# A change to a kernel

A Trainium2 kernel in Tile for eight cores. Each change is traced through the code before it is run; then its result is given, and at the end why.

## The inputs

From the reference program:

~~~python
D_MODEL = 2048
BATCH = 1
SEQ = 256
DEPTH = 1
SWA_Q_HEADS = 16
SWA_KV_HEADS = 2
SWA_HEAD_DIM = 64
SWA_WINDOW = 128
GDN_HEADS = 4
GDN_HEAD_DIM = 128
GDN_CONV = 4
GDN_CHUNK = 64
N_MEM = 256
XA_HEADS = 4
XA_HEAD_DIM = 128
D_FF = 4 * D_MODEL
N_BRANCH = 3
RMS_EPS = 1e-6
L2_EPS = 1e-6
SWA_Q_W = SWA_Q_HEADS * SWA_HEAD_DIM
SWA_KV_W = SWA_KV_HEADS * SWA_HEAD_DIM
GDN_W = GDN_HEADS * GDN_HEAD_DIM
XA_W = XA_HEADS * XA_HEAD_DIM
IN_SPLITS = (SWA_Q_W, SWA_KV_W, SWA_KV_W, 3 * GDN_W, GDN_HEADS, GDN_HEADS, GDN_W, XA_W, N_BRANCH * D_MODEL)
IN_WIDTH = sum(IN_SPLITS)
kernel_name = 'hybrid_swa_sink_gdn_memxattn_relu2_block'
_drawn_inputs = setup_float32
def setup_float32(seed: int = 0) -> dict:
    key = jax.random.key(0)
    ks = jax.random.split(key, 20)
    f32 = jnp.float32
    L, D = DEPTH, D_MODEL
    def nrm(k, shape, scale):
        return jax.random.normal(k, shape, f32) * scale
    x = nrm(ks[0], (BATCH, SEQ, D), 1.0)
    mem = nrm(ks[1], (BATCH, N_MEM, D), 1.0)
    g_mix = 1.0 + nrm(ks[2], (L, D), 0.02)
    w_in = nrm(ks[3], (L, D, IN_WIDTH), D ** -0.5)
    sinks = nrm(ks[4], (L, SWA_Q_HEADS), 0.5)
    conv_w = nrm(ks[5], (L, GDN_CONV, 3 * GDN_W), GDN_CONV ** -0.5)
    a_log = jnp.log(jax.random.uniform(ks[6], (L, GDN_HEADS), f32, 1.0, 16.0))
    dt = jnp.exp(jax.random.uniform(ks[7], (L, GDN_HEADS), f32, math.log(1e-3), math.log(1e-1)))
    dt_bias = dt + jnp.log(-jnp.expm1(-dt))
    gdn_norm_w = 1.0 + nrm(ks[8], (L, GDN_HEAD_DIM), 0.02)
    g_mem = 1.0 + nrm(ks[9], (L, D), 0.02)
    w_mem_kv = nrm(ks[10], (L, D, 2 * XA_W), D ** -0.5)
    w_swa_up = nrm(ks[11], (L, SWA_Q_W, D), SWA_Q_W ** -0.5)
    w_gdn_up = nrm(ks[12], (L, GDN_W, D), GDN_W ** -0.5)
    w_xa_up = nrm(ks[13], (L, XA_W, D), XA_W ** -0.5)
    w_out = nrm(ks[14], (L, D, D), D ** -0.5)
    g_mlp = 1.0 + nrm(ks[15], (L, D), 0.02)
    w_mlp_in = nrm(ks[16], (L, D, D_FF), D ** -0.5)
    w_mlp_out = nrm(ks[17], (L, D_FF, D), D_FF ** -0.5)
    g_final = 1.0 + nrm(ks[18], (D,), 0.02)
    return {'x': x, 'mem': mem, 'g_mix': g_mix, 'w_in': w_in, 'sinks': sinks, 'conv_w': conv_w,
            'a_log': a_log, 'dt_bias': dt_bias, 'gdn_norm_w': gdn_norm_w, 'g_mem': g_mem,
            'w_mem_kv': w_mem_kv, 'w_swa_up': w_swa_up, 'w_gdn_up': w_gdn_up, 'w_xa_up': w_xa_up,
            'w_out': w_out, 'g_mlp': g_mlp, 'w_mlp_in': w_mlp_in, 'w_mlp_out': w_mlp_out,
            'g_final': g_final}
def setup_float32(seed=0):
    import zlib
    import numpy as np
    out = dict(_drawn_inputs(seed))
    spreads = {}
    factors = {'g_mix': 4.746,
     'sinks': 200.0,
     'gdn_norm_w': 23.003,
     'g_mem': 36.314,
     'g_mlp': 13.191,
     'g_final': 22.861}
    for name, (base, spread) in spreads.items():
        noise = np.random.default_rng([zlib.crc32(name.encode()), seed]).standard_normal(out[name].shape)
        drawn = base * np.exp(spread * noise) if base else spread * noise
        out[name] = __import__('jax').numpy.asarray(drawn.astype(out[name].dtype))
    for name, factor in factors.items():
        out[name] = (out[name] * factor).astype(out[name].dtype)
    return out
def setup_inputs():
    return {k: jnp.asarray(v).astype(jnp.bfloat16) for k, v in setup_float32(0).items()}
~~~

## The kernel

This version passes the check below. Parts that the changes do not touch are left out, as marked.

~~~python
import numpy as np
import ml_dtypes
import concourse.bass as bass
from concourse import mybir
from concourse.kernels.custom_comms.mesh import tile_mesh_einops_device
BF = mybir.dt.bfloat16
F32 = mybir.dt.float32
F32R = mybir.dt.float32r
OP = mybir.AluOpType
AF = mybir.ActivationFunctionType
GROUPS = [list(range(8))]
EPS = 1e-6
# ... lines 13 to 16 left out
def _consts():
    i = np.arange(128)
    part, free = i[:, None], i[None, :]
    ident = (part == free)
# ... lines 21 to 30 left out
def kernel(tc, ins, outs):
    nc = tc.nc
    V, S, T, G, Y = nc.vector, nc.scalar, nc.tensor, nc.gpsimd, nc.sync
    pid = nc.partition_id()
    j2, hh, g4, i4 = pid // 2, pid % 2, pid // 4, pid % 4
# ... lines 36 to 44 left out
    with es:
        P0 = es.enter_context(tc.sbuf_pool(name="persist", bufs=1))
        PW = es.enter_context(tc.sbuf_pool(name="wide", bufs=NW))
        pt_cm = tc.sbuf_pool(name="temps", bufs=1)
        PT = pt_cm.__enter__()
        PS = es.enter_context(tc.psum_pool(name="psum", bufs=1))
        def ps_mm(shape, name):
            return PS.tile(shape, F32, name=name, tag="mm", bufs=4)
        def ps_g(shape, name, dt=F32):
            return PS.tile(shape, dt, name=name, tag="g", bufs=2)
        def ps_t(shape, name, dt=BF):
            return PS.tile(shape, dt, name=name, tag="t", bufs=2)
        def wide(name, dt=BF):
            n = 4096 if dt == BF else 2048
            return PW.tile([128, n], dt, name=name, tag="w8")
        def act(o, i, f, **kw):
            return S.activation(o, i, f, **kw)
# ... lines 62 to 66 left out
        def bulk(o, i):
            d = Y.dma_start(out=o, in_=i)
            if len(bulk_q) >= DEPTH:
                tc.add_manual_dep(d.ins, bulk_q[-DEPTH].ins.name, DEP, reason="bounded loads in flight")
            bulk_q.append(d)
            return d
        def pk(n, w=128):
            return pack[:, 128 * n:128 * n + w]
        ident = P0.tile([128, 128], BF, name="ident")
# ... lines 76 to 80 left out
        S.dma_start(out=vrow[0:16], in_=ins["g_mix"][0].rearrange("(k p) -> k p", p=128))
        S.dma_start(out=ident[:], in_=ident_d[:, :])
        Y.dma_start(out=xt[1], in_=ins["x"][0, 128:256])
        wg = wide("wg")[:].rearrange("p (k n) -> p k n", k=16)
        gcol = 1280 + i4 * 512 + g4 * 256 + ((i4 + 1) // 4) * 8
        for c in range(2):
            bulk(wg[:, 8 * c:8 * c + 8], w_in[:, 8 * c:8 * c + 8, bass.ds(gcol, 256)])
        S.preload_act_table_set("natural_log_exp_and_others")
        for m in range(3):
            G.dma_start(out=vrow2[4 * m:4 * m + 4], in_=ins["conv_w"][0, :, bass.ds(512 * m + j2 * 128, 128)])
        G.dma_start(out=vrow2[12:13], in_=ins["gdn_norm_w"][0:1])
        G.dma_start(out=vrow2[13:15], in_=ins["g_mlp"][0, bass.ds(pid * 256, 256)].rearrange("(k p) -> k p", p=128))
        adt = P0.tile([128, 2], BF, name="adt")
        G.dma_start(out=adt[:, 0:1], in_=ins["a_log"][0:1, bass.ds(j2, 1)].broadcast_to([128, 1]))
        G.dma_start(out=adt[:, 1:2], in_=ins["dt_bias"][0:1, bass.ds(j2, 1)].broadcast_to([128, 1]))
        sinkb = P0.tile([128, 2], BF, name="sinkb")
        G.dma_start(out=sinkb[:], in_=ins["sinks"][0:1, bass.ds(pid * 2, 2)].broadcast_to([128, 2]))
        gmem = P0.tile([128, 16], BF, name="gmem")
        G.dma_start(out=gmem[:], in_=ins["g_mem"][0].rearrange("(p k) -> p k", k=16))
        wab = P0.tile([128, 16, 8], BF, name="wab")
        Y.dma_start(out=wab[:], in_=w_in[:, :, 2816:2824])
        pack = P0.tile([128, 7 * 128 + 384], BF, name="pack")
        Y.dma_start(out=pack[:], in_=pack_d[:, :])
        mt_w = wide("mt")
        mt = [mt_w[:, 2048 * h:2048 * h + 2048] for h in range(2)]
        for h in range(2):
            bulk(mt[h], ins["mem"][0, 128 * h:128 * h + 128])
        wx = wide("wx")[:].rearrange("p (a k n) -> p a k n", a=2, k=16)
        wkv8, wqc = wx[:, 0], wx[:, 1]
        wgate0 = wide("wgate0")[:].rearrange("p (k n) -> p k n", k=16)
        def load_gate(b, t):
            return [bulk(t[:, 8 * c:8 * c + 8], w_in[:, 8 * c:8 * c + 8, bass.ds(3848 + 2048 * b + pid * 256, 256)])
                    for c in range(2)]
        load_gate(0, wgate0)
        bulk(wkv8, ins["w_mem_kv"][0].rearrange("(p k) n -> p k n", k=16))
        ws = wide("ws")[:].rearrange("p (a k n) -> p a k n", a=2, k=16)
        wsq, wskv = ws[:, 0], ws[:, 1]
        gs = PT.tile([128, 8, 132], BF, name="gs")
        G.memset(gs[:], 0.0)
        onesf = P0.tile([128, 128], F32, name="onesf")
        G.memset(onesf[:], 1.0)
        onesr = P0.tile([128, 128], F32R, name="onesr")
        G.tensor_copy(onesr[:], onesf[:])
        identf = P0.tile([128, 128], F32, name="identf")
        G.tensor_copy(identf[:], ident[:])
        upf = P0.tile([128, 128], F32, name="upf")
        G.tensor_copy(upf[:], pk(0))
        upr = P0.tile([128, 128], F32R, name="upr")
        G.tensor_copy(upr[:], pk(0))
        identr = P0.tile([128, 128], F32R, name="identr")
        G.tensor_copy(identr[:], ident[:])
        epsc = P0.tile([128, 2], F32, name="epsc")
        V.memset(epsc[:, 0:1], EPS)
        V.memset(epsc[:, 1:2], 4 * EPS)
        hmask = P0.tile([128, 2], F32, name="hmask")
        V.memset(hmask[:], 0.0)
        V.memset(hmask[:, bass.ds(hh, 1)], 1.0)
        ss = P0.tile([128, 4], F32, name="ss")
        rs = P0.tile([128, 4], F32, name="rs")
        ssm = P0.tile([128, 4], F32, name="ssm")
        kvr = wide("kvr", F32)[:].rearrange("p (r f) -> p r f", r=8)
        junk, junk2 = [kvr.rearrange("p r f -> p (r f)")[:, 1024 * i:1024 * i + 1024].bitcast(BF) for i in range(2)]
        def rstd(o, i, n):
            act(o, i, AF.Ln, scale=1.0 / n, bias=epsc[:, 0:1])
            act(o, o, AF.Exp, scale=-0.5)
        rbc = P0.tile([128, 2, 256], F32, name="rbc")
        vec = P0.tile([128, 48], F32, name="vec")
        xg = wide("xg")[:].rearrange("p (k n) -> p k n", k=16)
        xr = [wide(f"xr{q}", F32R)[:].rearrange("p (k n) -> p k n", k=8) for q in range(2)]
        def rowbcast(which, scale):
            p = ps_t([128, 2, 128], f"prb{which}", F32)
            d = P0.tile([128, 2, 128], F32R, name=f"diag{which}")
            for h in range(2):
                V.tensor_scalar(d[:, h], identf[:], scale[:, h:h + 1], None, OP.mult)
                T.matmul(p[:, h], onesr[:], d[:, h], start=True, stop=True)
            V.tensor_copy(rbc[:, which], p[:].rearrange("p h f -> p (h f)"))
        mt_t = {}
        wkvf = wide("wkvf", F32R)[:].rearrange("p (k n) -> p k n", k=16)
        wqcf = wide("wqcf", F32R)[:].rearrange("p (k n) -> p k n", k=16)
        mr = [wide(f"mr{q}", F32R)[:].rearrange("p (k n) -> p k n", k=8) for q in range(2)]
        ET = mybir.EngineType
        with tc.manual_schedule(engines={ET.PE, ET.DVE, ET.Activation}):
            warm = P0.tile([128, 512], BF, name="warm")
            V.memset(warm[:], 0.0)
            pwarm = ps_g([128, 512], "pwarm")
            for n in range(8):
                T.matmul(pwarm[:], warm[:, 0:128], warm[:], start=True, stop=True)
            vps = ps_t([128, 48], "vps", BF)
            T.transpose(vps[:, 0:16], vrow[:], ident[0:16, 0:16])
            V.tensor_copy(vec[:, 0:16], vps[:, 0:16])
            act(junk, xt[0], AF.Square, accum_out=ss[:, 0:1])
            act(junk, xt[1], AF.Square, accum_out=ss[:, 1:2])
            rstd(rs[:, 0:2], ss[:, 0:2], 2048)
            xtp = []
            for h in range(2):
                for q in range(2):
                    p = PS.tile([128, 8, 128], BF, name=f"xtp{h}{q}", tag="mm", bufs=4)
                    for k in range(8):
                        T.transpose(p[:, k], xt[h][:, 128 * (8 * q + k):128 * (8 * q + k) + 128], ident[:])
                    V.tensor_tensor(xg[:, 8 * q:8 * q + 8, 128 * h:128 * h + 128], p[:],
                                    vec[:, 8 * q:8 * q + 8].unsqueeze(2).broadcast_to([128, 8, 128]), OP.mult)
                    last_act = S.copy(xr[q][:, :, 128 * h:128 * h + 128], p[:])
            for c in range(4):
                act(junk[:, 0:1024], mt[c // 2][:, 1024 * (c % 2):1024 * (c % 2) + 1024], AF.Square, accum_out=ssm[:, c:c + 1])
            pg = [ps_g([128, 256], f"pg{hl}") for hl in range(2)]
            for q in range(2):
                for hl in range(2):
                    for k in range(8 * q, 8 * q + 8):
                        last_pg = T.matmul(pg[hl][:], wg[:, k, 128 * hl:128 * hl + 128], xg[:, k], start=k == 0, stop=k == 15)
            rowbcast(0, rs[:, 0:2])
            for hl in range(2):
                V.tensor_tensor(gs[:, 2 * hl, 3:131], pg[hl][:, 0:128], rbc[:, 0, 0:128], OP.mult)
                V.tensor_tensor(gs[:, 2 * hl + 1, 0:131], pg[hl][:, 125:256], rbc[:, 0, 125:256], OP.mult)
            last_dve = V.tensor_copy(gs[:, 4:8], gs[:, 0:4])
            vps2 = ps_t([128, 48], "vps2", BF)
            last_pe = T.transpose(vps2[:, 0:15], vrow2[0:15], ident[0:15, 0:15])
# ... lines 197 to 199 left out
        exchange(gr[:], gs[:], "a2a", rearrange="R p S f -> S p R f")
        wgate = [wgate0] + [wide(f"wgate{b}")[:].rearrange("p (k n) -> p k n", k=16) for b in range(1, 3)]
        d = bulk(wqc, w_in[:, :, bass.ds(3336 + j2 * 128, 128)])
        tc.add_manual_dep(d.ins, last_dve.ins.name, DEP, reason="behind the exchange")
        bulk(wsq, w_in[:, :, bass.ds(pid * 128, 128)])
        bulk(wskv[:, :, 0:64], w_in[:, :, bass.ds(1024 + g4 * 64, 64)])
        bulk(wskv[:, :, 64:128], w_in[:, :, bass.ds(1152 + g4 * 64, 64)])
        load_gate(1, wgate[1])
        load_gate(2, wgate[2])
        xo = P0.tile([128, 2, 256], BF, name="xo")
        for h in range(2):
            G.dma_start(out=xo[:, h], in_=ins["x"][0, 128 * h:128 * h + 128, bass.ds(pid * 256, 256)])
        wup = wide("wup")[:].rearrange("p (k n) -> p k n", k=16)
        kv = lambda n: ins[n][0].rearrange("(k p) n -> p k n", p=128)
        bulk(wup[:, 0:8], kv("w_swa_up")[:, :, bass.ds(pid * 256, 256)])
        bulk(wup[:, 12:16], kv("w_xa_up")[:, :, bass.ds(pid * 256, 256)])
        bulk(wup[:, 8:12], kv("w_gdn_up")[:, :, bass.ds(pid * 256, 256)])
        wout = wide("wout")[:].rearrange("p (k n) -> p k n", k=16)
        for c in range(2):
            bulk(wout[:, 8 * c:8 * c + 8], kv("w_out")[:, 8 * c:8 * c + 8, bass.ds(pid * 256, 256)])
        gf = P0.tile([128, 256], BF, name="gf")
        Y.dma_start(out=gf[:], in_=ins["g_final"][bass.ds(pid * 256, 256)].unsqueeze(0).broadcast_to([128, 256]))
        pool_anchor = [x for x in nc.cur_bb.bb.instructions if x.engine == ET.Pool][-1]
        with tc.issue_after(pool_anchor):
            for wd, wsrc, gv in ((wkvf, wkv8, gmem), (wqcf, wqc, vec)):
# ... lines 225 to 261 stand in the diff
        for h in range(2):
            for k in range(16):
                if h + k == 0:
                    with tc.issue_after(last_pe.ins):
                        T.matmul(pab[:, h], xg[:, k, 128 * h:128 * h + 128], wab[:, k], start=True, stop=False)
                else:
                    T.matmul(pab[:, h], xg[:, k, 128 * h:128 * h + 128], wab[:, k], start=k == 0, stop=k == 15)
        mtp = []
        for q in range(2):
            for h in range(2):
                p = PS.tile([128, 8, 128], BF, name=f"mtp{h}{q}", tag="mm", bufs=4)
                for k in range(8):
                    T.transpose(p[:, k], mt[h][:, 8 * q + k::16], ident[:])
                mtp.append(p)
        def mem_copy(q, eng, hs):
            for h in hs:
                for e in range(2):
                    eng(mr[q][:, 4 * e:4 * e + 4, 128 * h:128 * h + 128], mtp[2 * q + h][:, 4 * e:4 * e + 4])
        abs_ = PT.tile([128, 2, 8], F32, name="abs_")
        for h in range(2):
            V.tensor_scalar(abs_[:, h], pab[:, h], rs[:, h:h + 1], None, OP.mult)
        ab = PT.tile([128, 2], F32, name="ab")
        abf = abs_[:].rearrange("p h c -> p (h c)")
        V.tensor_copy(ab[:, 0:1], abf[:, bass.ds(hh * 8 + j2, 1)])
        V.tensor_copy(ab[:, 1:2], abf[:, bass.ds(hh * 8 + j2 + 4, 1)])
# ... lines 287 to 289 left out
        V.tensor_tensor(sc[:, 0:1], ab[:, 0:1], adf[:, 1:2], OP.add)
        stt(sc[:, 1:2], sc[:, 0:1], -1.0, sc[:, 0:1], OP.mult, OP.min)
        act(sc[:, 2:3], sc[:, 1:2], AF.Exp)
        act(sc[:, 3:4], sc[:, 2:3], AF.Ln, bias=1.0)
        act(sc[:, 4:5], adf[:, 0:1], AF.Exp)
        stt(sc[:, 5:6], sc[:, 0:1], 0.0, sc[:, 3:4], OP.max, OP.add)
        stt(sc[:, 6:7], sc[:, 5:6], -1.0, sc[:, 4:5], OP.mult, OP.mult)
        act(sc[:, 7:8], ab[:, 1:2], AF.Exp, scale=-1.0)
        act(sc[:, 7:8], sc[:, 7:8], AF.Ln, bias=1.0)
        act(sc[:, 8:9], sc[:, 7:8], AF.Exp, scale=-1.0)
# ... lines 300 to 303 left out
        pgc = ps_t([128, 257], "pgc", F32)
# ... lines 305 to 307 left out
        for c in range(12):
            V.tensor_scalar(dg[:, c], ident[:], vec[:, 32 + c:33 + c], None, OP.mult)
        mem_copy(0, S.copy, (0, 1))
        V.tensor_tensor(ss[:, 2:4], ssm[:, 0:4:2], ssm[:, 1:4:2], OP.add)
        rstd(rs[:, 2:4], ss[:, 2:4], 2048)
        gate(0, 0)
        fill(0.066 * 22)
        qk4 = PT.tile([128, 4, 132], BF, name="qk4")
        V.tensor_copy(qk4[:], gr[:, bass.ds(g4 * 4, 4)])
        cv = ps_g([128, 3, 128], "cv")
# ... lines 318 to 327 left out
        act(d1[:], d1[:], AF.Exp, scale=-1.0)
        act(dT[:], dT[:], AF.Exp)
# ... lines 330 to 339 left out
        act(th[:], cv[:], AF.Exp, scale=-1.0)
        act(th[:], th[:], AF.Ln, bias=1.0)
        act(th[:], th[:], AF.Exp, scale=-1.0)
# ... lines 343 to 345 left out
        act(sq[:], s2[:, 0:2], AF.Square)
        e1r = PT.tile([128, 128], F32, name="e1r")
        act(e1r[:], row[:, 0:128], AF.Exp)
        act(sc[:, 9:10], gc, AF.Exp)
# ... lines 350 to 355 stand in the diff
        kvT = PT.tile([128, 256], BF, name="kvT")
        def kv_done(p):
# ... lines 358 to 387 stand in the diff
        T.matmul(pkk[:], kh, qkh[:], start=True, stop=True)
        L4 = PT.tile([128, 4, 128], F32R, name="L4")
        kk = pkk[:, 1].unsqueeze(1).broadcast_to([128, 2, 128])
# ... lines 391 to 397 stand in the diff
            pq2 = ps_g([128, 3, 128], f"dq{n}")
            T.matmul(pq2[:, 2], A[:, 0], A[:, 1], start=True, stop=True)
            T.matmul(pq2[:, 0], A[:, 1], Q[:, 0], start=True, stop=True)
            T.matmul(pq2[:, 1], Q[:, 0], A[:, 1], start=True, stop=True)
            b4 = PT.tile([128, 128], F32R, name=f"b4{n}")
            S.copy(b4[:], pq2[:, 2])
            Q1 = PT.tile([128, 2, 128], F32R, name=f"q1{n}")
# ... lines 405 to 417 stand in the diff
        T.matmul(ps1[:, 1], L4[:, 0], L4[:, 1], start=True, stop=True)
        A2 = PT.tile([128, 2, 128], F32R, name="A2")
        S.copy(A2[:], ps1[:])
# ... lines 421 to 434 stand in the diff
        ps5 = ps_g([128, 4, 128], "ps5")
        T.matmul(ps5[:, 2], AB[:, 1], AB[:, 0], start=True, stop=True)
        T.matmul(ps5[:, 3], AB[:, 0], AB[:, 1], start=True, stop=True)
        T.matmul(ps5[:, 0], AB[:, 1], X8[:, 0], start=True, stop=True)
        T.matmul(ps5[:, 1], X8[:, 0], AB[:, 1], start=True, stop=True)
        A2b = PT.tile([128, 2, 128], F32R, name="A2b")
# ... lines 441 to 447 stand in the diff
        def kv_scale():
            V.tensor_scalar(uwr[:, 0], pkv[:, 0], beta, None, OP.mult)
# ... lines 450 to 456 stand in the diff
        PTt = PT.tile([128, 128], F32R, name="PTt")
# ... lines 458 to 469 stand in the diff
        act(zt[:], zt[:], AF.Exp, scale=-1.0)
        zs = PT.tile([128, 128], F32, name="zs")
        stt(zs[:], qk4[:, 3, 3:131], vec[:, 44:45], zt[:], OP.mult, OP.mult)
        psl = ps_g([128, 128], "psl")
        T.matmul(psl[:], kdec[:], uw[:, 0], start=True, stop=True)
        ssend = PT.tile([128, 128], BF, name="ssend")
        V.tensor_copy(ssend[:], psl[:])
        srecv = PT.tile([128, 8, 128], BF, name="srecv")
        exchange(srecv[:], ssend[:], "state", repeat="R p f -> S p R f")
        def out_start(po, n):
            osq = PT.tile([128, 128], F32R, name=f"osq{n}")
            act(osq[:], po[:], AF.Square)
            oz = PT.tile([128, 128], F32, name=f"oz{n}")
            V.tensor_tensor(oz[:], po[:], zs[:], OP.mult)
            return osq, oz
        def out_end(osq, oz, n):
            pos = ps_g([128, 128], f"pos{n}")
            pm = T.matmul(pos[:], onesr[:], osq[:], start=True, stop=True)
            orr = PT.tile([128, 128], F32, name=f"orr{n}")
            rstd(orr[:], pos[:], 128)
            V.tensor_tensor(sb[n][:], oz[:], orr[:], OP.mult)
            exchange(gb[n][:], sb[n][:], f"gdn{n}", repeat="R p f -> S p R f")
            return pm
# ... lines 493 to 566 stand in the diff
        V.tensor_tensor(wst[:, 3], skf, wst[:, 1], OP.subtract)
        sp = PT.tile([128, 2, 384], F32, name="sp")
        spn = PT.tile([128, 2, 384], BF, name="spn")
        cs = (slice(0, 128), slice(128, 384))
        for n in range(2):
            for a in range(2):
# ... lines 573 to 578 stand in the diff
            for a in range(2):
                i = 2 * n + a
                if a:
# ... lines 582 to 600 stand in the diff
                T.transpose(pst[:, 3 * a + t], spn[:, a, 128 * t:128 * t + 128], ident[:])
# ... lines 602 to 608 stand in the diff
            T.matmul(pso[r, 0:128], vt[:, 0], spt[:, 3 * a], start=True, stop=True)
# ... lines 610 to 632 stand in the diff
        def up(h):
            tk = slice(128 * h, 128 * h + 128)
            ms = PL.tile([128, 2, 128], BF, name=f"ms{h}")
            pa = ps_mm([128, 2, 128], f"pua{h}")
            pc = ps_t([128, 2, 128], f"puc{h}", F32)
            pb = ps_g([128, 2, 128], f"pub{h}")
# ... lines 639 to 645 stand in the diff
                c = slice(128 * m, 128 * m + 128)
                for k in range(4):
                    T.matmul(pc[:, m], wup[:, 12 + k, c], ga[:, 2 * k + h, 256:384], start=k == 0, stop=k == 3)
            tcx = PL.tile([128, 2, 128], F32, name=f"tcx{h}")
            V.tensor_tensor(tcx[:], tg[:, h, 2], pc[:], OP.mult)
            V.tensor_tensor(tb[:], tb[:], tcx[:], OP.add)
# ... lines 652 to 658 stand in the diff
            t = PL.tile([128, 8, 2, 128], BF, name=f"gm{h}")
# ... lines 660 to 667 stand in the diff
            p = ps_mm([128, 2, 128], f"pwo{h}")
# ... lines 669 to 676 stand in the diff
            act(hq[:], ht[:], AF.Square)
            t = PL.tile([128, 8, 2, 128], BF, name=f"g3{h}")
            exchange(t[:].rearrange("p r m f -> p r (m f)"), hs[:].rearrange("p m f -> p (m f)"), f"h{h}",
                     repeat="R p f -> S p R f")
            hqs.append(hq)
            g3.append(t)
            hT.append(ht)
        up(0)
        fill_all()
        up(1)
# ... lines 687 to 693 stand in the diff
                for e in range(2):
                    for k in range(16):
# ... lines 696 to 707 stand in the diff
                    rt = PL.tile([128, 4, 128], BF, name=f"rt{h}{c}")
                V.tensor_tensor(rt[:, 2 * (c % 2):2 * (c % 2) + 2], rl[:], p[:], OP.mult)
                if c % 2:
                    q = 2 * h + c // 2
                    exchange(rg[q].rearrange("p r m t -> p r (m t)"), rt[:].rearrange("p m t -> p (m t)"), f"act{q}",
                             repeat="R p f -> S p R f")
        hrow, hsum = [], []
        hst = PL.tile([128, 2, 2], F32, name="hst")
        for h in range(2):
            p = ps_t([128, 260], f"pht{h}", F32)
            for m in range(2):
                T.transpose(p[:, 128 * m:128 * m + 128], hT[h][:, m], identf[:])
            for m in range(2):
                T.matmul(p[:, 256:258], hqs[h][:, m], onesr[:, 0:2], start=m == 0, stop=m == 1)
            t = PL.tile([128, 256], F32, name=f"hrow{h}")
            S.copy(t[:], p[:, 0:256])
            V.tensor_copy(hst[:, h], p[:, 256:258])
            hrow.append(t)
        hsg = PL.tile([128, 8, 4], F32, name="hsg")
        exchange(hsg[:], hst[:].rearrange("p h c -> p (h c)"), "hsum", repeat="R p f -> S p R f")
        hss = PL.tile([128, 4], F32, name="hss")
        V.tensor_reduce(hss[:], hsg[:].rearrange("p r c -> p c r"), mybir.AxisListType.X, OP.add)
        V.tensor_scalar(hss[:], hss[:], 1.0 / 2048, EPS, OP.mult, OP.add)
        V.reciprocal(hss[:], hss[:])
        for h in range(2):
            po_ = ps_mm([128, 256], f"pmo{h}")
            n = 0
            for q in range(2):
                for r in range(8):
                    for m in range(4):
                        kk_ = 8 * r + 4 * q + m
                        T.matmul(po_[:], rg[2 * h + q][:, r, m], wmo[kk_ // 16][:, kk_ % 16], start=n == 0, stop=n == 63)
                        n += 1
            x2 = PL.tile([128, 256], F32, name=f"x2{h}")
            stt(x2[:], po_[:], hss[:, 2 * h:2 * h + 1], hrow[h][:], OP.mult, OP.add)
# ... lines 743 to 745 left out
            act(fj[:], x2[:], AF.Square, accum_out=fs[:, 2:3])
# ... lines 747 to 750 left out
            exchange(frb[:], fo[:], f"fin{h}", repeat="R p f -> S p R f")
            V.tensor_reduce(fs[:, 0:1], frb[:, :, 256:258], mybir.AxisListType.XY, OP.add)
# ... lines 753 to 755 left out
            act(ot[:, 5:8], frb[:, 5:8, 0:256], AF.Copy, scale=fs[:, 1:2])
            Y.dma_start(out=out[128 * h:128 * h + 128].rearrange("t (r f) -> t r f", r=8), in_=ot[:])
~~~

## The check

Each version is built for the chip and then run in the instruction-level simulator with its race detector on. The run must end, and the outputs must be finite and agree with the reference within bounds. A version can fail by a data race, a semaphore race, a deadlock, NaN or inf, wrong values, a read of memory that it has not written, or a refusal by the build. The simulator fills memory that was never written with NaN and refuses most reads of bytes that still belong to an earlier tile. Tile gives a tile its slot at its first write; tiles of one tag take their slots in the order in which the code first writes them, while other ready work may be reordered; a deadlock over slots is found when the kernel is built.

## Change 1, to the kernel above

~~~diff
--- before.py
+++ after.py
@@ -225,37 +225,52 @@
                 for c in range(4):
                     G.tensor_tensor(wd[:, 4 * c:4 * c + 4], wsrc[:, 4 * c:4 * c + 4],
                                     gv[:, 4 * c:4 * c + 4].unsqueeze(2).broadcast_to([128, 4, 128]), OP.mult)
-        queue = deque()
-        def fill(t):
+        queue, pend = deque(), deque()
+        held = [0]
+        def drain(n=1000):
+            while n > 0 and pend:
+                pend.popleft()()
+                n -= 1
+        def fill(t, n=0):
+            drain(n)
             while t > 0 and queue:
                 cost, go = queue.popleft()
                 go()
                 t -= cost
         def fill_all():
             fill(1e9)
-        def later(n, cost, alloc, mm, done):
+            drain()
+        def later(n, cost, alloc, mm, stages):
             box = []
+            def free():
+                held[0] -= 1
             def step(k):
                 if k == 0:
+                    while held[0] >= 2:
+                        drain(1)
+                    held[0] += 1
                     box.append(alloc())
                 mm(box[0], k)
                 if k == n - 1:
-                    done(box[0])
+                    st = stages(box[0])
+                    pend.append(st[0])
+                    pend.append(free)
+                    pend.extend(st[1:])
             for k in range(n):
                 queue.append((cost, lambda k=k: step(k)))
         tg = P0.tile([128, 2, 3, 2, 128], BF, name="tg")
         def gate(h, b):
             tk = slice(128 * h, 128 * h + 128)
-            def done(p):
-                gt = P0.tile([128, 2, 128], F32, name=f"gt{h}{b}", tag="gt", bufs=2)
-                V.tensor_tensor(gt[:], p[:], rbc[:, 0, tk].unsqueeze(1).broadcast_to([128, 2, 128]), OP.mult)
-                V.tensor_scalar(gt[:], gt[:], -80.0, None, OP.max)
-                act(gt[:], gt[:], AF.Exp, scale=-1.0)
-                act(gt[:], gt[:], AF.Ln, bias=1.0)
-                act(tg[:, h, b], gt[:], AF.Exp, scale=-1.0)
+            def stages(p):
+                gt = P0.tile([128, 2, 128], F32, name=f"gt{h}{b}", tag="gt", bufs=3)
+                return [lambda: V.tensor_tensor(gt[:], p[:], rbc[:, 0, tk].unsqueeze(1).broadcast_to([128, 2, 128]), OP.mult),
+                        lambda: V.tensor_scalar(gt[:], gt[:], -80.0, None, OP.max),
+                        lambda: act(gt[:], gt[:], AF.Exp, scale=-1.0),
+                        lambda: act(gt[:], gt[:], AF.Ln, bias=1.0),
+                        lambda: act(tg[:, h, b], gt[:], AF.Exp, scale=-1.0)]
             later(32, 0.066, lambda: ps_mm([128, 2, 128], f"pgt{h}{b}"),
                   lambda p, n: T.matmul(p[:, n // 16], wgate[b][:, n % 16, 128 * (n // 16):128 * (n // 16) + 128], xg[:, n % 16, tk],
-                                        start=n % 16 == 0, stop=n % 16 == 15), done)
+                                        start=n % 16 == 0, stop=n % 16 == 15), stages)
         order = tc.manual_schedule(engines={ET.PE, ET.DVE, ET.Activation})
         order.__enter__()
         pab = ps_t([128, 2, 8], "pab", F32)
@@ -350,6 +365,7 @@
         V.tensor_tensor(sc[:, 10:11], sc[:, 9:10], beta, OP.mult)
         V.tensor_scalar(sc[:, 12:13], gc, row[:, 127:128], None, OP.subtract)
         act(sc[:, 13:14], sc[:, 12:13], AF.Exp, scale=-1.0)
+        diag1 = P0.tile([128, 2, 128], F32R, name="diag1")
         kvs = PT.tile([128, 256], F32, name="kvs")
         qc = PT.tile([128, 128], F32, name="qc")
         qT = PT.tile([128, 256], BF, name="qT")
@@ -358,30 +374,39 @@
             V.tensor_tensor(kvs[:], p[:], rbc[:, 1], OP.mult)
             exchange(kvr, kvs[:], "kv", repeat="R p f -> S p R f")
         gate(1, 0)
+        for h in range(2):
+            V.tensor_scalar(diag1[:, h], identf[:], rs[:, 2 + h:3 + h], None, OP.mult)
         mem_copy(1, V.tensor_copy, (0,))
-        mem_copy(1, S.copy, (1,))
-        fill_all()
+        fill(1e9)
         later(16, 0.131, lambda: ps_mm([128, 256], "pmk"),
-              lambda p, k: T.matmul(p[:], wkvf[:, k], mr[k // 8][:, k % 8], start=k == 0, stop=k == 15), kv_done)
+              lambda p, k: T.matmul(p[:], wkvf[:, k], mr[k // 8][:, k % 8], start=k == 0, stop=k == 15),
+              lambda p: [lambda: kv_done(p)])
+        later(16, 0.131, lambda: ps_mm([128, 256], "pq"),
+              lambda p, k: T.matmul(p[:], wsq[:, k], xg[:, k], start=k == 0, stop=k == 15),
+              lambda p: [lambda: V.tensor_tensor(qT[:], p[:], rbc[:, 0], OP.mult)])
+        later(16, 0.131, lambda: ps_mm([128, 256], "pkvs"),
+              lambda p, k: T.matmul(p[:], wskv[:, k], xg[:, k], start=k == 0, stop=k == 15),
+              lambda p: [lambda: V.tensor_tensor(kvT[:], p[:], rbc[:, 0], OP.mult)])
         later(16, 0.066, lambda: ps_mm([128, 128], "pqc"),
               lambda p, k: T.matmul(p[:], wqcf[:, k], xr[k // 8][:, k % 8, bass.ds(hh * 128, 128)], start=k == 0, stop=k == 15),
-              lambda p: V.tensor_tensor(qc[:], p[:], rbc[:, 0, bass.ds(hh * 128, 128)], OP.mult))
-        later(16, 0.131, lambda: ps_mm([128, 256], "pq"),
-              lambda p, k: T.matmul(p[:], wsq[:, k], xg[:, k], start=k == 0, stop=k == 15),
-              lambda p: V.tensor_tensor(qT[:], p[:], rbc[:, 0], OP.mult))
-        later(16, 0.131, lambda: ps_mm([128, 256], "pkvs"),
-              lambda p, k: T.matmul(p[:], wskv[:, k], xg[:, k], start=k == 0, stop=k == 15),
-              lambda p: V.tensor_tensor(kvT[:], p[:], rbc[:, 0], OP.mult))
+              lambda p: [lambda: V.tensor_tensor(qc[:], p[:], rbc[:, 0, bass.ds(hh * 128, 128)], OP.mult)])
         gate(0, 1)
+        gate(0, 2)
+        gate(1, 1)
+        gate(1, 2)
         pss = ps_g([128, 2, 128], "pss")
         T.matmul(pss[:], onesr[:], sq[:], start=True, stop=True)
-        rowbcast(1, rs[:, 2:4])
+        prb1 = ps_t([128, 2, 128], "prb1", F32)
+        for h in range(2):
+            T.matmul(prb1[:, h], onesr[:], diag1[:, h], start=True, stop=True)
+        pend.appendleft(lambda: V.tensor_copy(rbc[:, 1], prb1[:].rearrange("p h f -> p (h f)")))
         rn = PT.tile([128, 2, 128], F32, name="rn")
         act(rn[:], pss[:], AF.Ln, bias=epsc[:, 0:1])
         act(rn[:], rn[:], AF.Exp, scale=-0.5)
+        mem_copy(1, S.copy, (1,))
         qkh = PT.tile([128, 2, 128], F32R, name="qkh")
         V.tensor_tensor(qkh[:], s2[:, 0:2], rn[:], OP.mult)
-        fill(1.3)
+        fill(0.8, 2)
         qh, kh = qkh[:, 0], qkh[:, 1]
         DSC = 128.0 ** -0.5
         pkk = ps_g([128, 2, 128], "pkk")
@@ -391,7 +416,7 @@
         V.tensor_tensor(L4[:, 0:2], kk, D4[:, 0:2], OP.mult)
         Q0 = PT.tile([128, 2, 128], F32R, name="Q0")
         V.tensor_tensor(Q0[:], identf[:].unsqueeze(1).broadcast_to([128, 2, 128]), L4[:, 0:2].bitcast(F32), OP.subtract)
-        fill(0.45)
+        fill(0.6, 2)
         def f32(t):
             return t.bitcast(F32)
         def double(n, A, Q, nf, extra=None):
@@ -405,13 +430,13 @@
             V.tensor_tensor(Q1[:], f32(Q[:]), pq2[:, 0:2], OP.add)
             if extra:
                 extra()
-            fill(nf)
+            fill(nf, 2)
             pq4 = ps_g([128, 2, 128], f"dr{n}")
             T.matmul(pq4[:, 0], b4[:], Q1[:, 0], start=True, stop=True)
             T.matmul(pq4[:, 1], Q1[:, 0], b4[:], start=True, stop=True)
             Q2 = PT.tile([128, 2, 128], F32R, name=f"q2{n}")
             V.tensor_tensor(Q2[:], f32(Q1[:]), pq4[:], OP.add)
-            fill(nf)
+            fill(nf, 2)
             return Q2
         ps1 = ps_g([128, 2, 128], "ps1")
         T.matmul(ps1[:, 0], L4[:, 1], L4[:, 0], start=True, stop=True)
@@ -421,14 +446,14 @@
         V.tensor_tensor(L4[:, 2:4], kk, D4[:, 2:4], OP.mult)
         qkt = PT.tile([128, 128], F32R, name="qkt")
         stt(qkt[:], pkk[:, 0], DSC, dTm[:], OP.mult, OP.mult)
-        fill(0.45)
-        X8 = double(0, A2, Q0, 0.5)
+        fill(0.6, 2)
+        X8 = double(0, A2, Q0, 0.6)
         ps4 = ps_g([128, 2, 128], "ps4")
         T.matmul(ps4[:, 0], X8[:, 1], L4[:, 2], start=True, stop=True)
         ps4_mm = T.matmul(ps4[:, 1], L4[:, 2], X8[:, 1], start=True, stop=True)
         AB = PT.tile([128, 2, 128], F32R, name="AB")
         S.copy(AB[:], ps4[:])
-        fill(0.3)
+        fill(0.6, 2)
         pkv = ps_t([128, 2, 128], "pkv", F32)
         T.transpose(pkv[:, 0], s2[:, 2], identf[:])
         T.transpose(pkv[:, 1], f32(kh), identf[:])
@@ -441,7 +466,7 @@
         S.copy(A2b[:], ps5[:, 2:4])
         Q0b = PT.tile([128, 2, 128], F32R, name="Q0b")
         V.tensor_tensor(Q0b[:], f32(X8[:]), ps5[:, 0:2], OP.subtract)
-        fill(0.45)
+        fill(0.6, 2)
         uwr = PT.tile([128, 2, 128], F32R, name="uwr")
         kdec = PT.tile([128, 128], F32R, name="kdec")
         qd = PT.tile([128, 128], F32, name="qd")
@@ -450,7 +475,7 @@
             V.tensor_scalar(uwr[:, 1], pkv[:, 1], sc[:, 10:11], None, OP.mult)
             V.tensor_scalar(kdec[:], pkv[:, 1], sc[:, 13:14], None, OP.mult)
             stt(qd[:], f32(qh), DSC, e1r[:], OP.mult, OP.mult)
-        X = double(1, A2b, Q0b, 0.5, kv_scale)
+        X = double(1, A2b, Q0b, 0.6, kv_scale)
         ps8 = ps_g([128, 3, 128], "ps8")
         T.matmul(ps8[:, 0], L4[:, 3], X[:, 1], start=True, stop=True)
         T.matmul(ps8[:, 1:3], X[:, 1], uwr[:], start=True, stop=True)
@@ -458,12 +483,12 @@
         S.copy(PTt[:], ps8[:, 0])
         w0 = PT.tile([128, 2, 128], F32R, name="w0")
         V.tensor_copy(w0[:], ps8[:, 1:3])
-        fill(0.5)
+        fill(0.6, 2)
         ps9 = ps_g([128, 2, 128], "ps9")
         T.matmul(ps9[:], PTt[:], w0[:], start=True, stop=True)
         uw = PT.tile([128, 2, 128], F32R, name="uw")
         V.tensor_tensor(uw[:], f32(w0[:]), ps9[:], OP.subtract)
-        fill(0.5)
+        fill(0.6, 2)
         zt = PT.tile([128, 128], F32, name="zt")
         act(zt[:], qk4[:, 3, 3:131], AF.Exp, scale=-1.0)
         act(zt[:], zt[:], AF.Ln, bias=1.0)
@@ -493,74 +518,42 @@
         gb = [P0.tile([128, 8, 128], BF, name=f"gb{h}") for h in range(2)]
         sb = [PT.tile([128, 128], BF, name=f"sb{h}") for h in range(2)]
         po0 = ps_g([128, 128], "po0")
-        T.matmul(po0[:], uw[:, 0], qkt[:], start=True, stop=True)
+        po0_mm = T.matmul(po0[:], uw[:, 0], qkt[:], start=True, stop=True)
         o0 = out_start(po0, 0)
         pqw = ps_g([128, 128], "pqw")
         T.matmul(pqw[:], uw[:, 1], qkt[:], start=True, stop=True)
         zz = PT.tile([128, 128], F32R, name="zz")
         V.tensor_tensor(zz[:], qd[:], pqw[:], OP.subtract)
-        fill(0.55)
-        out_end(*o0, 0)
-        fill(0.066 * 40)
-        sin = PT.tile([128, 128], F32R, name="sin")
-        with tc.high_priority():
-            sin_op = V.tensor_scalar(sin[:], srecv[:].rearrange("p r f -> p (r f)")[:, bass.ds(j2 * 256, 128)], hmask[:, 1:2], None, OP.mult)
-        po = ps_g([128, 128], "po")
-        T.matmul(po[:], uw[:, 0], qkt[:], start=True, stop=False)
-        T.matmul(po[:], sin[:], zz[:], start=False, stop=True)
-        o1 = out_start(po, 1)
-        fill(0.55)
-        pos1_mm = out_end(*o1, 1)
-        fill_all()
-        for b, h in ((2, 0), (1, 1), (2, 1)):
-            gate(h, b)
         kvrf = kvr.rearrange("p r f -> p (r f)")
         mk = PT.tile([128, 256], F32, name="mk")
         mvT = PT.tile([128, 256], F32, name="mvT")
-        with tc.issue_after(sin_op.ins):
-            V.tensor_copy(mk[:], kvrf[:, bass.ds(j2 * 256, 256)])
-            V.tensor_copy(mvT[:], kvrf[:, bass.ds(j2 * 256 + 1024, 256)])
+        kd = PT.tile([128, 256], BF, name="kd")
+        vt = PT.tile([128, 2, 64], BF, name="vt")
+        mv = PT.tile([128, 2, 128], BF, name="mv")
         pkd = ps_t([128, 256], "pkd", F32)
         T.matmul(pkd[:], pack[0:64, 6 * 128:7 * 128], kvT[0:64], start=True, stop=True)
-        kd = PT.tile([128, 256], BF, name="kd")
         S.copy(kd[:], pkd[:])
-        pvt = ps_t([128, 2, 128], "pvt")
-        for t in range(2):
-            T.transpose(pvt[:, t], kvT[:, 128 * t:128 * t + 128], ident[:])
-        vt = PT.tile([128, 2, 64], BF, name="vt")
-        V.tensor_copy(vt[:], pvt[:, :, 64:128])
-        psx = ps_g([128, 256], "psx")
-        T.matmul(psx[:], qc[:], mk[:], start=True, stop=True)
-        pmv = ps_g([128, 2, 128], "pmv")
-        for t in range(2):
-            T.transpose(pmv[:, t], mvT[:, 128 * t:128 * t + 128], identf[:])
-        mv = PT.tile([128, 2, 128], BF, name="mv")
-        S.copy(mv[:], pmv[:])
+        V.tensor_copy(mk[:], kvrf[:, bass.ds(j2 * 256, 256)])
+        V.tensor_copy(mvT[:], kvrf[:, bass.ds(j2 * 256 + 1024, 256)])
+        fill(0.4)
+        out_end(*o0, 0)
         mask = pack[:, 7 * 128:7 * 128 + 384]
         pw = []
         for a in range(2):
             r = slice(64 * a, 64 * a + 64)
-            p = ps_t([128, 384], f"pw{a}", F32)
+            p = ps_mm([128, 384], f"pw{a}")
             T.matmul(p[:], ident[:], mask, start=True, stop=False)
             T.matmul(p[:, 128:384], qT[r, 128:256], kd[r, :], start=False, stop=False)
             T.matmul(p[:, 0:128], qT[r, 0:128], kd[r, 0:128], start=False, stop=True)
             pw.append(p)
-        fill(0.6)
-        XS = 128.0 ** -0.5
-        xst = PT.tile([128, 4], F32, name="xst")
-        V.tensor_reduce(xst[:, 0:1], psx[:], mybir.AxisListType.X, OP.max)
-        V.tensor_scalar(xst[:, 1:2], xst[:, 0:1], -XS, None, OP.mult)
-        xp = PT.tile([128, 256], F32, name="xp")
-        act(xp[:], psx[:], AF.Exp, scale=XS, bias=xst[:, 1:2], accum_out=xst[:, 2:3])
-        V.reciprocal(xst[:, 3:4], xst[:, 2:3])
-        xpn = PT.tile([128, 256], BF, name="xpn")
-        V.tensor_scalar(xpn[:], xp[:], xst[:, 3:4], None, OP.mult)
+        psx = ps_g([128, 256], "psx")
+        T.matmul(psx[:], qc[:], mk[:], start=True, stop=True)
         wst = PT.tile([128, 6, 4], F32, name="wst")
         for a in range(2):
             V.tensor_reduce(wst[:, 0, a:a + 1], pw[a][:, 0:128], mybir.AxisListType.X, OP.max)
             V.tensor_reduce(wst[:, 0, 2 + a:3 + a], pw[a][:, 128:384], mybir.AxisListType.X, OP.max)
         sk4 = PT.tile([128, 2, 2], F32, name="sk4")
-        sk_op = V.tensor_copy(sk4[:], sinkb[:].unsqueeze(1).broadcast_to([128, 2, 2]))
+        V.tensor_copy(sk4[:], sinkb[:].unsqueeze(1).broadcast_to([128, 2, 2]))
         skf = sk4[:].rearrange("p a b -> p (a b)")
         stt(wst[:, 1], wst[:, 0], 0.125, skf, OP.mult, OP.max)
         V.tensor_scalar(wst[:, 2], wst[:, 1], -1.0, None, OP.mult)
@@ -573,6 +566,27 @@
                 i = 2 * n + a
                 act(sp[:, a, cs[n]], pw[a][:, cs[n]], AF.Exp, scale=0.125, bias=wst[:, 2, i:i + 1], accum_out=wst[:, 4, i:i + 1])
         act(wst[:, 3], wst[:, 3], AF.Exp)
+        XS = 128.0 ** -0.5
+        xst = PT.tile([128, 4], F32, name="xst")
+        V.tensor_reduce(xst[:, 0:1], psx[:], mybir.AxisListType.X, OP.max)
+        V.tensor_scalar(xst[:, 1:2], xst[:, 0:1], -XS, None, OP.mult)
+        xp = PT.tile([128, 256], F32, name="xp")
+        act(xp[:], psx[:], AF.Exp, scale=XS, bias=xst[:, 1:2], accum_out=xst[:, 2:3])
+        pvt = ps_t([128, 2, 128], "pvt")
+        for t in range(2):
+            T.transpose(pvt[:, t], kvT[:, 128 * t:128 * t + 128], ident[:])
+        V.tensor_copy(vt[:], pvt[:, :, 64:128])
+        pmv = ps_t([128, 2, 128], "pmv", F32)
+        for t in range(2):
+            T.transpose(pmv[:, t], mvT[:, 128 * t:128 * t + 128], identf[:])
+        V.tensor_copy(mv[:], pmv[:])
+        sin = PT.tile([128, 128], F32R, name="sin")
+        sin_op = V.tensor_scalar(sin[:], srecv[:].rearrange("p r f -> p (r f)")[:, bass.ds(j2 * 256, 128)], hmask[:, 1:2], None, OP.mult)
+        fill(1.0)
+        po = ps_g([128, 128], "po")
+        T.matmul(po[:], uw[:, 0], qkt[:], start=True, stop=False)
+        T.matmul(po[:], sin[:], zz[:], start=False, stop=True)
+        o1 = out_start(po, 1)
         V.tensor_tensor(wst[:, 5], wst[:, 3], wst[:, 4], OP.add)
         V.reciprocal(wst[:, 5], wst[:, 5])
         for n in range(2):
@@ -582,19 +596,11 @@
                     act(spn[:, a, cs[n]], sp[:, a, cs[n]], AF.Copy, scale=wst[:, 5, i:i + 1])
                 else:
                     V.tensor_scalar(spn[:, a, cs[n]], sp[:, a, cs[n]], wst[:, 5, i:i + 1], None, OP.mult)
-        fill(0.066 * 32)
-        pxt = ps_g([128, 2, 128], "pxt", BF)
-        for t in range(2):
-            T.transpose(pxt[:, t], xpn[:, 128 * t:128 * t + 128], ident[:])
-        xpt = PT.tile([128, 2, 128], BF, name="xpt")
-        V.tensor_copy(xpt[:], pxt[:])
-        fill(0.6)
-        sa = PT.tile([128, 384], BF, name="sa")
-        pxo = ps_g([128, 128], "pxo")
-        for t in range(2):
-            T.matmul(pxo[:], mv[:, t], xpt[:, t], start=t == 0, stop=t == 1)
-        S.copy(sa[:, 256:384], pxo[:])
-        fill(0.7)
+        fill(0.5)
+        pos1_mm = out_end(*o1, 1)
+        V.reciprocal(xst[:, 3:4], xst[:, 2:3])
+        xpn = PT.tile([128, 256], BF, name="xpn")
+        V.tensor_scalar(xpn[:], xp[:], xst[:, 3:4], None, OP.mult)
         pst = ps_t([128, 6, 128], "pst")
         for a in range(2):
             for t in range(3):
@@ -602,7 +608,13 @@
         spt = PT.tile([128, 6, 128], BF, name="spt")
         S.copy(spt[:, 0:3], pst[:, 0:3])
         V.tensor_copy(spt[:, 3:6], pst[:, 3:6])
-        fill(0.55)
+        pxt = ps_g([128, 2, 128], "pxt", BF)
+        for t in range(2):
+            T.transpose(pxt[:, t], xpn[:, 128 * t:128 * t + 128], ident[:])
+        xpt = PT.tile([128, 2, 128], BF, name="xpt")
+        V.tensor_copy(xpt[:], pxt[:])
+        fill(0.3)
+        sa = PT.tile([128, 384], BF, name="sa")
         pso = ps_t([128, 256], "pso", F32)
         for a in range(2):
             r = slice(64 * a, 64 * a + 64)
@@ -610,23 +622,38 @@
             T.matmul(pso[r, 128:256], vt[:, 0], spt[:, 3 * a + 1], start=True, stop=False)
             T.matmul(pso[r, 128:256], vt[:, 1], spt[:, 3 * a + 2], start=False, stop=True)
         V.tensor_copy(sa[:, 0:256], pso[:])
+        pxo = ps_g([128, 128], "pxo")
+        for t in range(2):
+            pxo_mm = T.matmul(pxo[:], mv[:, t], xpt[:, t], start=t == 0, stop=t == 1)
+        S.copy(sa[:, 256:384], pxo[:])
         ga = wide("ga")[:, 0:3072].rearrange("p (r f) -> p r f", r=8)
         exchange(ga, sa[:], "attn", repeat="R p f -> S p R f")
-        fill(2.4)
+        drain()
+        fill(4.3)
+        drain()
         xres = P0.tile([128, 2, 2, 128], F32, name="xres")
         for h in range(2):
             p = ps_t([128, 2, 128], f"pxr{h}")
             for m in range(2):
                 T.transpose(p[:, m], xo[:, h, 128 * m:128 * m + 128], ident[:])
             S.copy(xres[:, h], p[:])
-        wmi = [wide(f"wmi{c}")[:].rearrange("p (k n) -> p k n", k=16) for c in range(4)]
-        def load_wmi(piece, after):
-            c, e = piece // 2, piece % 2
-            d = bulk(wmi[c][:, 8 * e:8 * e + 8], kv("w_mlp_in")[:, 8 * e:8 * e + 8, bass.ds(pid * 1024 + 256 * c, 256)])
+        wmi, wmo, rg = [None] * 4, [None] * 4, [None] * 4
+        def load(t, c, e, after):
+            src = kv("w_mlp_in")[:, 8 * e:8 * e + 8, bass.ds(pid * 1024 + 256 * c, 256)] if t is wmi else \
+                kv("w_mlp_out")[:, 16 * c + 8 * e:16 * c + 8 * e + 8, bass.ds(pid * 256, 256)]
+            d = bulk(t[c][:, 8 * e:8 * e + 8], src)
             tc.add_manual_dep(d.ins, after.ins.name, DEP, reason="between exchanges")
-        load_wmi(0, sin_op)
-        load_wmi(1, pos1_mm)
-        wmo = [wide(f"wmo{c}")[:].rearrange("p (k n) -> p k n", k=16) for c in range(4)]
+        for t, c in ((wmi, 0), (wmi, 1), (wmi, 2), (rg, 0), (wmi, 3), (wmo, 0), (wmo, 1), (wmo, 2), (wmo, 3), (rg, 1), (rg, 2), (rg, 3)):
+            n = "wmi" if t is wmi else "wmo" if t is wmo else "rg"
+            t[c] = wide(f"{n}{c}")[:].rearrange("p (k n) -> p k n", k=16)
+        pieces = deque((t, c, e) for t in (wmi, wmo) for c in range(4) for e in range(2))
+        def load_next(n, after):
+            for _ in range(n):
+                if pieces:
+                    load(*pieces.popleft(), after)
+        load_next(2, po0_mm)
+        load_next(2, pos1_mm)
+        load_next(2, pxo_mm)
         gm, hT, g3, hqs = [], [], [], []
         pt_cm.__exit__(None, None, None)
         PL = es.enter_context(tc.sbuf_pool(name="late", bufs=1, reuse_waits="tile"))
@@ -639,7 +666,7 @@
             for m in range(2):
                 c = slice(128 * m, 128 * m + 128)
                 for k in range(4):
-                    mb = T.matmul(pb[:, m], wup[:, 8 + k, c], gb[h][:, 2 * k + h], start=k == 0, stop=k == 3)
+                    T.matmul(pb[:, m], wup[:, 8 + k, c], gb[h][:, 2 * k + h], start=k == 0, stop=k == 3)
             tb = PL.tile([128, 2, 128], F32, name=f"tb{h}")
             V.tensor_tensor(tb[:], tg[:, h, 1], pb[:], OP.mult)
             for m in range(2):
@@ -652,7 +679,7 @@
             for m in range(2):
                 c = slice(128 * m, 128 * m + 128)
                 for k in range(8):
-                    T.matmul(pa[:, m], wup[:, k, c], ga[:, k, tk], start=k == 0, stop=k == 7)
+                    pa_mm = T.matmul(pa[:, m], wup[:, k, c], ga[:, k, tk], start=k == 0, stop=k == 7)
             ta = PL.tile([128, 2, 128], F32, name=f"ta{h}")
             V.tensor_tensor(ta[:], tg[:, h, 0], pa[:], OP.mult)
             V.tensor_tensor(ms[:], tb[:], ta[:], OP.add)
@@ -660,8 +687,7 @@
             exchange(t[:].rearrange("p r m f -> p r (m f)"), ms[:].rearrange("p m f -> p (m f)"), f"mrg{h}",
                      repeat="R p f -> S p R f")
             gm.append(t)
-            if h == 0:
-                load_wmi(2, mb)
+            load_next(2, pa_mm)
         def proj(h):
             ht = PL.tile([128, 2, 128], F32, name=f"hT{h}")
             hs = PL.tile([128, 2, 128], BF, name=f"hs{h}")
@@ -669,8 +695,7 @@
             for m in range(2):
                 for r in range(16):
                     mo = T.matmul(p[:, m], wout[:, r, 128 * m:128 * m + 128], gm[h][:, r // 2, r % 2], start=r == 0, stop=r == 15)
-            if h == 0:
-                load_wmi(3, mo)
+            load_next(2, mo)
             V.tensor_tensor(ht[:], p[:], xres[:, h], OP.add)
             V.tensor_tensor(hs[:, 0:2], ht[:], vec[:, 45:47].unsqueeze(2).broadcast_to([128, 2, 128]), OP.mult)
             hq = PL.tile([128, 2, 128], F32R, name=f"hq{h}")
@@ -687,7 +712,7 @@
         proj(0)
         proj(1)
         order.__exit__(None, None, None)
-        rg = [wide(f"rg{q}")[:].rearrange("p (r m t) -> p r m t", r=8, m=4) for q in range(4)]
+        rg = [t.rearrange("p k n -> p (k n)").rearrange("p (r m t) -> p r m t", r=8, m=4) for t in rg]
         for h in range(2):
             for c in range(4):
                 p = ps_mm([128, 2, 128], f"pmi{h}{c}")
@@ -696,12 +721,7 @@
                         mi = T.matmul(p[:, e], wmi[c][:, k, 128 * e:128 * e + 128], g3[h][:, k // 2, k % 2],
                                       start=k == 0, stop=k == 15)
                         if h + c + e + k == 0:
-                            for piece in range(4, 8):
-                                load_wmi(piece, mi)
-                            for cc in range(4):
-                                for f in range(2):
-                                    bulk(wmo[cc][:, 8 * f:8 * f + 8],
-                                         kv("w_mlp_out")[:, 16 * cc + 8 * f:16 * cc + 8 * f + 8, bass.ds(pid * 256, 256)])
+                            load_next(16, mi)
                 rl = PL.tile([128, 2, 128], F32, name=f"rl{h}{c}", tag="rl", bufs=2)
                 act(rl[:], p[:], AF.Relu)
                 if c % 2 == 0:
~~~

### Trace

1. Inventory, in the diff's order.
   - `queue, pend`, `held`, `drain(n)`, `fill(t, n=0)`: evacuations move from the end of a matmul group into a second deque. `later` takes `stages`. `gt` goes from 2 to 3 buffers.
   - `diag1` is a named F32R tile. `prb1` (tag t) replaces `rowbcast(1, ...)`, and its copy goes to the front of `pend`.
   - The queue order becomes pmk, pq, pkvs, pqc, gate(0,1), gate(0,2), gate(1,1), gate(1,2). `mem_copy(1, S.copy, (1,))` moves after `rn`.
   - The fills of the solve become `fill(0.8, 2)` and `fill(0.6, 2)`.
   - Attention: pw0 and pw1 move to tag mm, psx, pvt and pmv are reordered, and `sin` and `po` come later.
   - Tail: new order of the `wide` calls for `wmi`, `wmo` and `rg` in tag w8. `load_next` is anchored to po0, pos1, pxo, `pa_mm`, `mo` and `mi`.

2. Which instructions does `pend` hold when the solve starts?
   - The first `fill(1e9)` empties the queue with n=0. gate(0,0) and gate(1,0) each allocate with `held` below 2, so neither drains.
   - Each gate leaves first-V, free, second-V, Exp, Ln, Exp: 12 entries. `pend.appendleft` adds the rbc copy, making 13, with held = 2.

3. Can the mm slots run out while mtp is still live?
   - mtp takes four slots. `mem_copy(0, S.copy, (0, 1))` frees two, which pgt00 and pgt10 take.
   - pmk's first write follows both halves of `mem_copy(1, ...)` in the code, and `while held[0] >= 2: drain(1)` emits a release first. Every release it could wait on is emitted earlier. This closes.

4. Fill steps, with cost 0.131 for pmk, pq and pkvs, and 0.066 after them.
   - F1, `fill(0.8, 2)`: six steps leave 0.014, so a seventh runs. Total 7.
   - Each `fill(0.6, 2)`: four steps leave 0.076, so a fifth runs. The fills are F2 after Q0, F3 after qkt, F4 and F5 in `double(0, ...)`, F6 after AB, F7 after Q0b, F8 and F9 in `double(1, ...)`. Totals: 12, 17, 22, 27, 32, 37, 42, 47.
   - F10, after w0: step 48 is the last of pkvs and leaves 0.469. Seven pqc steps leave 0.007, so an eighth runs.
   - F11, after uw: pqc steps 9 to 16 use 0.528, and two steps of gate(0,1) finish the fill.

5. `pend` over the same fills.
   - F1 drains the rbc copy and V of gate(0,0). pmk's allocation then finds held = 2 and pops that gate's free.
   - F2 drains two. F3 drains two; pmk ends in F3 and appends kv_done and free; pq's allocation pops V of gate(1,0) and its free. F4 and F5 drain two each, which uses all 13.
   - F6 drains kv_done and its free, leaving held = 1 (pq). pq ends on step 32 and appends its qT entry and free.
   - F7 drains qT and free. F8 and F9 find `pend` empty. In F10 pkvs ends and appends its kvT entry and free, and pqc takes held to 2.
   - F11 starts with `drain(2)`: kvT and free, held = 1. Only after that does pqc's step 16 append `V.tensor_tensor(qc[:], ...)` and free. The first step of gate(0,1) sees held = 1, does not drain, and makes held 2.
   - State after F11: `pend` = [qc copy, free].

6. Are the operands of pkd, pw and mk written by then?
   - `T.matmul(pkd[:], ..., kvT[0:64], ...)` comes after F11, which emitted the kvT write. qT was written in F7. `kd` is written by `S.copy(kd[:], pkd[:])` before the pw matmuls.
   - `mk` reads `kvrf`, whose exchange was emitted by kv_done in F6. All of these close.
   - mm slots at pw: pqc and pgt01 are live, so pw0 and pw1 take the last two. Exactly four, and no mm tile is first written before the Exp that reads pw. This closes.

7. Is `qc` written before `T.matmul(psx[:], qc[:], mk[:], start=True, stop=True)`?
   - Code from F11 to that line: zt, zs, psl, ssend and its exchange, `out_start(po0, 0)`, pqw, zz, pkd, kd, mk, mvT, `fill(0.4)`, `out_end(*o0, 0)`, pw0, pw1. Every line of this stretch is printed.
   - The only call that can drain is `fill(0.4)`. Its n is 0, and `drain(0)` runs nothing. It takes seven more steps of gate(0,1), to step 9 of 32. None has k == 0, so the `held` loop is not entered.
   - `out_end` calls neither `fill` nor `drain`. The psx matmul is therefore traced while the only writer of `qc` is still a closure in `pend`.

8. When is `qc` written?
   - `fill(1.0)` has n=0: sixteen steps bring gate(0,1) to 25. `fill(0.5)` takes eight: seven finish gate(0,1), and the eighth starts gate(0,2). That one finds held = 2, and `drain(1)` emits the qc write, long after psx.
   - No other line writes `qc`, a `PT` tile with its own name. At psx it has had no first write, so it has no slot with data of its own. The later write can only be ordered after the read, so the matmul is not moved behind it.
   - In the old code `done` emitted the qc write on pqc's last step, so deferral opened the gap.

9. Remaining places, briefly.
   - tag g: psx is read by the xp Exp before po is written, and pos0 by `rstd` before that. Two slots are enough.
   - tag t: pkd is copied to kd, then pvt and pmv are copied out before pst. This closes.
   - `tg` in `up(0)`: `fill(4.3)` takes 66 steps, past gate(0,2), and `drain()` follows, so `tg[:, 0, 2]` is written.
   - `diag1` is written by V before the prb1 matmuls. `rbc[:, 1]` is copied in F1, before kv_done in F6.
   - tag w8: `NW` is among the left-out lines, so slot supply cannot be settled.

10. Weighing. The read of `qc` at psx precedes its only write on every schedule, because the Python order fixes it. Slot supply in w8 is only an open point. The forecast is a read of memory never written, found at the psx matmul. If that read were let through, the NaN fill would be what it returned.

Verdict before the run: it reads memory that it has not written, or goes out of bounds (chance of passing: 3 in 100).

### Result

The version read memory that it had not written, or went out of bounds.

~~~text
concourse.bass_interp.WorkerFailure: Worker process crashed during simulation: 4 (exit code 1)
Worker 4 raised RuntimeError: Attempt to read data for sbuf tensor qc_528 (id: 70) accessed memory that's uninitialized
~~~

## Trying a fix

Steps 7 and 8 found this fault: `qc_528` in the message is the `qc` tile, read uninitialized on worker 4 by the psx matmul. The repair must drain its pending copy before psx; `fill(0.4)` is the last draining point ahead, so it gets a count of 2.

~~~diff
--- before.py
+++ after.py
@@ -536,5 +536,5 @@
         V.tensor_copy(mk[:], kvrf[:, bass.ds(j2 * 256, 256)])
         V.tensor_copy(mvT[:], kvrf[:, bass.ds(j2 * 256 + 1024, 256)])
-        fill(0.4)
+        fill(0.4, 2)
         out_end(*o0, 0)
         mask = pack[:, 7 * 128:7 * 128 + 384]
~~~

After F11 `pend` holds the qc copy and its free, so a drain of 2 emits both before psx. Then `held` is 1, and gate(0,2) starts in `fill(0.5)` without a drain. Its mm tile finds a slot, since pqc and both pw tiles have been read by then. Fill step counts stay the same. The exchanges remain the main risk, which the first fault may have hidden. Chance of passing: 85 in 100.

The patched version passed the check.

The run confirms that draining qc's copy before psx cures this fault, with no second fault under the check; the patched version was not run on a chip. The edit undoes no line and gives up only a little of the deferral, since the qc evacuation now stands ahead of `out_end(*o0, 0)`. The order still rests on step counts: by the same count a `drain()` directly before the psx matmul would also mend it (not run). It would not rest on how many entries `pend` holds, but it would still need pqc's last step to have run by then.

## Why change 1 failed

The rule that decides the case comes from the code: a closure in `pend` is no instruction until it is popped, and Tile can order only what has been emitted. Before the change, `done` emitted each evacuation on the last step of its own matmul group, so finishing the group was enough.

A chip would be harmed: the matmul would take whatever bytes lay there, so the cross-attention scores would likely be wrong (not run).

The trace in hindsight. The forecast was right. Steps 7 and 8 decided it, resting on the state that step 5 reached, and they hold on a recount. Step 9 passes over `fill(0.3)`, which does not alter its conclusion that gate(0,2) finishes. It leaves slot supply in w8 open because `NW` is left out; the patched version keeps the same load order and passed, which settles that doubt.

To carry over. When an evacuation is moved from the end of its matmul group into a deferred queue, list every reader of its output and count whether the queue is popped that far before the reader is emitted. Note whether each fill drains before or after the group it finishes.
